# A change to a kernel

A Trainium2 kernel in raw Bass. Each change is traced through the code before it is run; then its result is given, and at the end why.

## The inputs

From the reference program:

~~~python
D_MODEL = 2048
BATCH = 1
SEQ = 256
DEPTH = 2
N_MIXERS = 2
N_HEADS = 16
HEAD_DIM = D_MODEL // N_HEADS
D_FF = 4 * D_MODEL
CONV_WIDTH = 3
Q_BLOCK = 128
N_ATTN_LAYERS = (DEPTH + 1) // 2
N_CONV_LAYERS = DEPTH // 2
N_MOD = 6
DEEPNORM_ALPHA = (2.0 * DEPTH) ** 0.25
DEEPNORM_BETA = (8.0 * DEPTH) ** -0.25
LN_EPS = 1e-5
MOD_INIT_SCALE = 0.1
kernel_name = "hybrid_stickbreak_shortconv_deepnorm_adaln"
_drawn_inputs = setup_inputs
def setup_inputs(seed: int = 0) -> dict:
    key = jax.random.key(seed)
    ks = jax.random.split(key, 20)
    d, f = D_MODEL, D_FF
    nrm = jax.random.normal
    x = nrm(ks[0], (BATCH, SEQ, d), jnp.float32)
    c = nrm(ks[1], (BATCH, d), jnp.float32)
    mod_w = nrm(ks[2], (DEPTH, d, N_MOD * d), jnp.float32) * (d ** -0.5) * MOD_INIT_SCALE
    mod_b = nrm(ks[3], (DEPTH, N_MOD * d), jnp.float32) * 0.01
    ln_g = 1.0 + 0.02 * nrm(ks[4], (DEPTH, 2, d), jnp.float32)
    ln_b = 0.02 * nrm(ks[5], (DEPTH, 2, d), jnp.float32)
    v_col_scale = jnp.concatenate([jnp.ones((2 * d,), jnp.float32),
                                   jnp.full((d,), DEEPNORM_BETA, jnp.float32)])
    attn_w_qkv = nrm(ks[6], (N_ATTN_LAYERS, d, 3 * d), jnp.float32) * (d ** -0.5) * v_col_scale
    attn_w_o = nrm(ks[7], (N_ATTN_LAYERS, d, d), jnp.float32) * (d ** -0.5) * DEEPNORM_BETA
    conv_w_in = nrm(ks[8], (N_CONV_LAYERS, d, 3 * d), jnp.float32) * (d ** -0.5)
    conv_w = nrm(ks[9], (N_CONV_LAYERS, CONV_WIDTH, d), jnp.float32) * (CONV_WIDTH ** -0.5)
    conv_b = nrm(ks[10], (N_CONV_LAYERS, d), jnp.float32) * 0.01
    conv_w_out = nrm(ks[11], (N_CONV_LAYERS, d, d), jnp.float32) * (d ** -0.5) * DEEPNORM_BETA
    mlp_w1 = nrm(ks[12], (DEPTH, d, f), jnp.float32) * (d ** -0.5) * DEEPNORM_BETA
    mlp_b1 = nrm(ks[13], (DEPTH, f), jnp.float32) * 0.01
    mlp_w2 = nrm(ks[14], (DEPTH, f, d), jnp.float32) * (f ** -0.5) * DEEPNORM_BETA
    mlp_b2 = nrm(ks[15], (DEPTH, d), jnp.float32) * 0.01
    return {"x": x, "c": c, "mod_w": mod_w, "mod_b": mod_b, "ln_g": ln_g, "ln_b": ln_b,
            "attn_w_qkv": attn_w_qkv, "attn_w_o": attn_w_o,
            "conv_w_in": conv_w_in, "conv_w": conv_w, "conv_b": conv_b, "conv_w_out": conv_w_out,
            "mlp_w1": mlp_w1, "mlp_b1": mlp_b1, "mlp_w2": mlp_w2, "mlp_b2": mlp_b2}
def setup_inputs(seed=0):
    import zlib
    import numpy as np
    out = dict(_drawn_inputs(seed))
    spreads = {}
    factors = {'mod_b': 5.646, 'conv_b': 8.0, 'mlp_b1': 8.0, 'mlp_b2': 5.372}
    for name, (base, spread) in spreads.items():
        noise = np.random.default_rng([zlib.crc32(name.encode()), seed]).standard_normal(out[name].shape)
        drawn = base * np.exp(spread * noise) if base else spread * noise
        out[name] = __import__('jax').numpy.asarray(drawn.astype(out[name].dtype))
    for name, factor in factors.items():
        out[name] = (out[name] * factor).astype(out[name].dtype)
    return out
~~~

## The kernel

This version passes the check below. Parts that the changes do not touch are left out, as marked.

~~~python
from contextlib import ExitStack
import numpy as np
import concourse.bass as bass
from concourse import mybir
F32 = mybir.dt.float32
F32R = mybir.dt.float32r
ALU = mybir.AluOpType
ACT = mybir.ActivationFunctionType
P = 128
CREDIT_RAW = 8
CREDIT_SPLIT = 4
CREDIT_BANKS = 2
CREDIT_STAGE = 2
SHIFT_M, SCALE_M, GATE_M, SHIFT_F, SCALE_F, GATE_F = range(6)
UNITS = 6
def build_trunk(nc, x, c, mod_w, mod_b, ln_g, ln_b, attn_w_qkv, attn_w_o,
                conv_w_in, conv_w, conv_b, conv_w_out, mlp_w1, mlp_b1, mlp_w2, mlp_b2, out):
    _, T, D = x.shape
    DEPTH = mod_w.shape[0]
    FF = mlp_w1.shape[2]
    KT = D // P
    TT = T // P
    HEADS = KT
    GC = 512
    GT = GC // P
    NCH = 8
    CK = KT // NCH
    NG = D // GC
    FC = FF // D
# ... lines 30 to 37 left out
    W_O = 3 * NG
    W_MLP = [W_O + NG, 0]
    W_CIN = W_MLP[0] + 2 * NG * FC
    W_COUT = W_CIN + 3 * NG
    W_MLP[1] = W_COUT + NG
    W_END = W_MLP[1] + 2 * NG * FC
    W_TAIL = [W_O, W_CIN - NG, W_COUT, W_END - NG]
# ... lines 45 to 49 left out
    UNIT_GROUPS = ([W_MLP[0] + f * 2 * NG + g for f in range(FC) for g in range(NG)]
                   + [W_CIN + i for i in range(3 * NG)]
                   + [W_MLP[1] + f * 2 * NG + g for f in range(FC) for g in range(NG)])
    QUADS = P // 32
    SWAP_DMAS = 16 * QUADS
    QUARTERS = KT // GT
# ... lines 56 to 61 left out
    CHUNKS = [(v, jj) for v, (_, _, jjs) in enumerate(VISITS) for jj in jjs]
    LAST_CHUNK = {v: n for n, (v, _) in enumerate(CHUNKS)}
    N_VISITS = len(VISITS)
    QC = QKV * PART_CH
    BANK0 = N_VISITS - W_O
    def goes_on(v):
        return LEADING <= v < 2 * LEADING or QKV + LEADING <= v < N_VISITS
    MODT = UNITS * KT
    RING = 5
    WIDE = 2 * GC
    WT = WIDE // P
    HALVES = D // WIDE
    UNIT_ORDER = [GATE_M, SHIFT_F, SCALE_F, GATE_F, UNITS + SHIFT_M, UNITS + SCALE_M, UNITS + SHIFT_F,
                  UNITS + SCALE_F, UNITS + GATE_M, UNITS + GATE_F]
    GATES = [GATE_M, GATE_F, UNITS + GATE_M, UNITS + GATE_F]
    STARTS = QUARTERS + 1
    N_BLOCKS = STARTS + HALVES * len(UNIT_ORDER)
    PAIRS = KT // 2
    START_TILES = 2 * PAIRS
    PART_OPS = 2 * PAIRS + 1
    def start_tiles(b):
        return slice(b * GT // 2, (b + 1) * GT // 2) if b < 2 else slice((b - 1) * GT, b * GT)
    def unit_of(b):
# ... lines 85 to 90 stand in the diff
        return max(i for i in range(b) if is_gate(i))
    def gates_split(b):
# ... lines 93 to 98 stand in the diff
        if i < START_TILES:
            return i // PAIRS * PART_OPS + 2 * (i % PAIRS + 1)
        return 2 * PART_OPS + i - START_TILES + 1
    def tile_loaded(i):
        return 16 * sum(2 if s < START_TILES else 1 for s in range(i % RING, i + 1, RING))
    def block_chained(b):
        return PART_OPS * (b + 1) if b < 2 else chained(KT * b - 1)
    AHEAD = 4
# ... lines 107 to 111 left out
    N_HEAD_TILES = sum(HEAD_TILES.values())
# ... lines 113 to 116 left out
    SUMS_AFTER = {18: 2, 38: 3, 52: 4, 69: 5, 82: 6, 92: 7, N_HEADS + 3: 9, N_HEADS + 20: 10}
    WRITE_AFTER = {20: 2, 42: 3, 56: 4, 73: 5, 86: 6, 96: 7, N_HEADS + 7: 9, N_HEADS + 26: 10}
# ... lines 119 to 129 left out
    def h_highs(n, t, q):
        return n * TT * NG + H_HIGH_ORDER.index((t, q)) + 1
    def h_lows(n, t, q):
        return n * TT * NG + H_LOW_ORDER.index((t, q)) + 1
    def room_for_tiles(n):
        w, j = divmod(n - SLOTS, NCH)
        if w == W_MLP[0] + 1 or w == W_CIN + 1 or w == W_MLP[1] + 1 or W_CIN + NG <= w < W_COUT and j not in (1, 3, 5):
# ... lines 137 to 145 stand in the diff
        room = sum(room_for_tiles(n) for n in range(n0, n1))
        assert last - first <= room
        for n in range(n0, n1):
            spread += room_for_tiles(n) * (last - first)
# ... lines 150 to 157 stand in the diff
    TILE_AT = [TILES_FIRST]
    for n in range(N_CHUNKS):
        TILE_AT.append(TILE_AT[-1] + TILES_OF[n] + (N_HEAD_TILES if n == N_HEADS - 1 else 0))
    assert TILE_AT[-1] == (N_BLOCKS - 1) * KT
    V_C, V_MODB, V_LNG = 0, KT, KT + DEPTH * MODT
    V_LNB = V_LNG + LNS * KT
    V_CW = V_LNB + LNS * KT
    V_CB = V_CW + 3 * KT
    V_B1 = V_CB + KT
    V_ALL = V_B1 + DEPTH * FF // P
    ctx = ExitStack()
    with ctx:
        def sb(name, shape, dt=F32):
            return ctx.enter_context(nc.sbuf_tensor(name, shape, dt))
        def sem(name):
            return ctx.enter_context(nc.semaphore(name))
        with ExitStack() as early:
            q_t = early.enter_context(nc.sbuf_tensor("q_t", [P, KT, T], F32))
            k_t = early.enter_context(nc.sbuf_tensor("k_t", [P, KT, T], F32))
            v_tok = early.enter_context(nc.sbuf_tensor("v_tok", [P, TT, D], F32))
            early.enter_context(nc.sbuf_tensor("under_res", [P, TT, D], F32))
        with ExitStack() as early:
            early.enter_context(nc.sbuf_tensor("under_hid", [P, 2, KT, T], F32R))
            spare_high = early.enter_context(nc.sbuf_tensor("spare_high", [P, SPARES, CK, GC], F32R))
            spare_low = early.enter_context(nc.sbuf_tensor("spare_low", [P, SPARES, CK, GC], F32R))
        hid_high = sb("hid_high", [P, KT, T], F32R)
        hid_low = sb("hid_low", [P, KT, T], F32R)
        y = sb("y", [P, KT, T])
        res = sb("res", [P, TT, D])
        h_high = sb("h_high", [P, KT, T], F32R)
        h_low = sb("h_low", [P, KT, T], F32R)
        raw = sb("raw", [P, NCH, CK, GC])
        w_high = sb("w_high", [P, SLOTS, CK, GC], F32R)
        w_low = sb("w_low", [P, SLOTS, CK, GC], F32R)
        mod_raw = sb("mod_raw", [P, RING, WIDE])
        mod_acc = sb("mod_acc", [P, 2, WIDE])
        gate_row = sb("gate_row", [P, D])
        stage = sb("stage", [P, 2, GT, T])
        with ExitStack() as before_tails:
            masked = before_tails.enter_context(nc.sbuf_tensor("masked", [P, P], F32R))
        gated = sb("gated", [P, GT, T + 2])
        ZC = T + P
# ... lines 200 to 206 stand in the diff
        vrow = sig_rows[:, 0:5 * P].rearrange("p (b n) -> p b n", b=5)
        vec = sb("vec", [P, V_ALL])
        mod = sb("mod", [P, DEPTH * MODT])
        cond = sb("cond", [P, 2, KT])
        coef = sb("coef", [P, LNS - 1, 3, KT])
        coef0 = sb("coef0", [P, KT])
        ident = sb("ident", [P, P])
        ones = sb("ones", [P, P], F32R)
        neg_ones = sb("neg_ones", [P, P])
# ... lines 216 to 221 stand in the diff
        BY_PE = 2
        root_diag = stage[:, 0, 0, 0:P]
        bank = [ctx.enter_context(nc.psum_tensor(f"bank{i}", [P, 512], F32)) for i in range(8)]
        mod_ps = bank[4]
        z_ps = [bank[(5, 6, 7, 0)[s % 4]] for s in range(HEADS - 1)] + [bank[4]]
        o_ps = [bank[2][:, 0:T], bank[3][:, 0:T]]
        x_ps = [bank[5], bank[6], bank[7], bank[4]]
# ... lines 229 to 240 left out
        H0_PIECES = [sum(len(h0_pieces(i)) for i in range(b + 1)) for b in range(STARTS)]
# ... lines 242 to 248 left out
        gate_in = sem("gate_in")
# ... lines 250 to 257 left out
        banks_free = sem("banks_free")
# ... lines 259 to 263 left out
        lifted = sem("lifted")
        pads = sem("pads")
        hidden_high = sem("hidden_high")
        squared = sem("squared")
        mod_chain = sem("mod_chain")
        gate_upper = sem("gate_upper")
        gate_split = sem("gate_split")
        mod_sums = sem("mod_sums")
# ... lines 272 to 277 stand in the diff
        cond_dve = sem("cond_dve")
        coefs = sem("coefs")
        h_act = sem("h_act")
        h0_high = sem("h0_high")
        h0_done = sem("h0_done")
        att_z, att_act, att_l = sem("att_z"), sem("att_act"), sem("att_l")
        att_sp, att_cum = sem("att_sp"), sem("att_cum")
        att_a, att_o = sem("att_a"), sem("att_o")
# ... lines 286 to 317 left out
        g_last, b_last = mod_rows_flat[:, 0:D], mod_rows_flat[:, D:2 * D]
        END = W_END - NG + NG - 1
        LAST = [w + NG - 1 for w in W_TAIL[:LNS - 1]]
        FIRST = [w + NG for w in W_TAIL[:LNS - 1]]
# ... lines 322 to 338 left out
            if n // NCH == END and n % NCH < SLOTS:
                halves = [t[:, :, :].rearrange("p k t -> p (k t)").rearrange("p (s c n) -> p s c n", s=SLOTS, c=CK)
                          for t in (h_high, h_low)]
                return halves[0][:, n % SLOTS], halves[1][:, n % SLOTS]
            slot = slot_of(n)
            if slot >= SLOTS:
                return spare_high[:, slot - SLOTS], spare_low[:, slot - SLOTS]
            return w_high[:, slot], w_low[:, slot]
# ... lines 347 to 352 stand in the diff
        feat = flat(stage[:, 1]).rearrange("p (a n s) -> p n a s", a=QUADS, s=32)
        def feat_of(m):
            return feat_quads[:, :, m * T // QUADS:(m + 1) * T // QUADS]
        def turned_h(q):
            return sig_rows[:, q * GC:(q + 1) * GC].rearrange("p (m t) -> p m t", m=GT)
        def cols(g):
            return slice(g * GC, (g + 1) * GC)
        def toks(t):
            return slice(t * P, (t + 1) * P)
        block = ctx.enter_context(nc.Block())
        @block.sync
        def _(sp_):
            mod_units = mod_rows[0].rearrange("p k (u n) -> p k u n", n=D)
            def weights(w):
                if w < W_MLP[0]:
                    return wo_rows, 0, (w - W_O) * GC
                if W_CIN <= w < W_COUT:
                    n, g = divmod(w - W_CIN, NG)
                    return cin_rows, 0, (1, 2, 0)[n] * D + g * GC
                if W_COUT <= w < W_MLP[1]:
                    return cout_rows, 0, (w - W_COUT) * GC
                layer = int(w >= W_MLP[1])
                f, g = divmod(w - W_MLP[layer], 2 * NG)
                if g < NG:
                    return w1_rows[layer], 0, f * D + g * GC
                return w2_rows[layer], f * KT, (g - NG) * GC
            def load_chunk(n):
                if n < N_O:
# ... lines 381 to 383 left out
                    src = qkv_rows[:, k:k + CK, g * GC:(g + 1) * GC]
                else:
                    rows, k0, col = weights(n // NCH)
                    k = k0 + CK * (n % NCH)
                    src = rows[:, k:k + CK, col:col + GC]
                sp_.wait_ge(raw_used, n + 1)
                sp_.dma_start(raw[:, n % NCH, :, :], src).then_inc(raw_in[n % NCH], 16)
            def load_tiles(i0, i1):
                for i in range(i0, i1):
                    b, k = divmod(i, KT)
                    if i >= RING:
                        sp_.wait_ge(mod_chain, chained(i - RING))
                    if b == 0:
                        part, pair = divmod(i, PAIRS)
                        part_cols = slice(part * GC // 2, (part + 1) * GC // 2)
                        for a in range(2):
                            sp_.dma_start(mod_raw[:, i % RING, a * GC:(a + 1) * GC].rearrange("p (u n) -> p u n", u=2),
                                          mod_units[:, 2 * pair + a, 0:2, part_cols]).then_inc(mod_in[i % RING], 16)
                    elif b < QUARTERS:
                        sp_.dma_start(mod_raw[:, i % RING, :].rearrange("p (a n) -> p a n", a=2),
                                      mod_units[:, k, 0:2, b * GC:(b + 1) * GC]).then_inc(mod_in[i % RING], 16)
                    else:
                        unit, half = unit_of(b + 1)
                        col = unit % UNITS * D + half * WIDE
                        sp_.dma_start(mod_raw[:, i % RING, :], mod_rows[unit // UNITS][:, k, col:col + WIDE]
# ... lines 409 to 411 left out
            sp_.dma_start(res[:, :, 0:GC], x_rows[:, :, 0:GC]).then_inc(x_in, 16)
# ... lines 413 to 417 left out
            for n in range(FIRST_STEP, N_HEADS + AHEAD):
                load_chunk(n)
                if n == X_LOAD:
                    sp_.dma_start(res[:, :, GC:D], x_rows[:, :, GC:D]).then_inc(x_in, 16)
# ... lines 422 to 428 left out
            load_tiles(TILE_AT[N_HEADS], TILE_AT[N_HEADS + AHEAD])
            def swap_quads(u):
                i = u - U_CIN
                if 0 < i <= NG:
                    sp_.wait_ge(y_copied, i)
                else:
                    sp_.wait_ge(post_done, CREDIT_STAGE + (u if i <= 0 else u - NG))
# ... lines 436 to 441 stand in the diff
            for n in range(N_HEADS + 2 * AHEAD, N_CHUNKS):
                load_chunk(n)
                upto = n + behind if n in swap_at else n
                load_tiles(tiles, TILE_AT[upto - AHEAD + 1])
                tiles = max(tiles, TILE_AT[upto - AHEAD + 1])
# ... lines 447 to 452 stand in the diff
                    if t == TT - 1 and q < BY_PE:
                        sp_.wait_ge(out_copied, q + 1)
                    else:
                        sp_.wait_ge(out_done, NG * t + q + 1 - (BY_PE if t == TT - 1 else 0))
                    sp_.dma_start(o_rows[:, t, cols(q)], res[:, t, cols(q)]).then_inc(out_dma, 16)
            sp_.wait_ge(out_dma, 16 * NG * TT)
        @block.gpsimd
        def _(pool):
# ... lines 461 to 478 left out
            def coefficients(n):
                half = n % 2
                g = vec[:, V_LNG + n * KT:V_LNG + (n + 1) * KT]
                b = vec[:, V_LNB + n * KT:V_LNB + (n + 1) * KT]
                k = coef[:, n]
                nl = (n + 1) // 2
                sh = nl * MODT + (SHIFT_M if half else SHIFT_F) * KT
                sc = sh + KT
                step(pool.tensor_scalar(k[:, SC1], mod[:, sc:sc + KT], 1.0, 1.0, ALU.add, ALU.mult))
                step(pool.tensor_tensor(k[:, A_], k[:, SC1], g, ALU.mult))
                step(pool.tensor_tensor(k[:, B_], k[:, SC1], b, ALU.mult))
                step(pool.tensor_tensor(k[:, B_], k[:, B_], mod[:, sh:sh + KT], ALU.add))
            need = [SCALE_F, UNITS + SCALE_M, UNITS + SCALE_F]
            for n in range(LNS - 1):
                pool.wait_ge(mod_done, mods_written(block_of(need[n])))
# ... lines 494 to 499 left out
        def _(act):
            batches = [
                [mod_b[0].rearrange("(k p) -> k p", p=P)],
                [mod_b[1].rearrange("(k p) -> k p", p=P)],
# ... lines 504 to 509 left out
            for b, parts in enumerate(batches):
                row = 0 if b else KT
                for part in parts:
                    n = part.shape[0]
                    act.dma_start(vrow[row:row + n, b, :], part).then_inc(small_in, 16)
                    row += n
            act.nop().then_inc(banks_free, CREDIT_BANKS)
            act.wait_ge(c_turned, 1)
            act.activation(cond[:, 0, :], c_ps, ACT.Exp, scale=-1.0).then_inc(cond_act, 1)
# ... lines 519 to 538 stand in the diff
                    b = GATE_AT[n]
                    act.wait_ge(mod_chain, block_chained(b))
                    if gates_split(b) > 1:
                        act.wait_ge(mod_sums, previous_gate(b) + 1)
                    act.activation(gate_high[:, :], mod_acc[:, b % 2, :], ACT.Copy).then_inc(gate_upper, 1)
                act.wait_ge(raw_in[n % NCH], n // NCH * 16 + 16)
                act.wait_ge(chunk_mult, free_after(n) + 1 + CREDIT_SPLIT)
                act.activation(chunk_slots(n)[0], raw[:, n % NCH], ACT.Copy).then_inc(high_done, 1)
            def highs(w, late=None, first=SLOTS, late_at=SLOTS + 2):
                for j in range(first, NCH):
                    high(w * NCH + j)
                    if late and j == late_at:
                        late()
# ... lines 552 to 571 left out
            def take_out(v):
                act.wait_ge(chunk_mult, LAST_CHUNK[v] + 1 + CREDIT_SPLIT)
                r, g, _ = VISITS[v]
                for src, dst in visit_banks(v):
                    ins = act.activation(dst, src, ACT.Copy,
                                         scale=ZSCALE if r == QUARTERS - 1 and g < NG else 1.0)
                ins.then_inc(parts_out if goes_on(v + 2) else banks_free, 1)
            def put_back(v):
                act.wait_ge(parts_out, sum(goes_on(u) for u in range(2, v + 1)))
                for dst, src in visit_banks(v):
                    ins = act.activation(dst, src, ACT.Copy)
                ins.then_inc(banks_free, 1)
            def make_h0(b):
                act.wait_ge(cond_dve, b + 4)
                act.wait_ge(turned, 5 + max(b, 1))
                for ks, rows in h0_pieces(b):
                    for t in range(ks.start, ks.stop):
                        act.activation(rows[:, t - ks.start, :], x_in_ps(t), ACT.Identity,
                                       scale=coef0[:, t:t + 1], bias=mod[:, t:t + 1]).then_inc(h_act, 1)
# ... lines 591 to 600 left out
            for n in range(1, N_O + SLOTS):
# ... lines 602 to 605 left out
                if n in visit_at:
                    v = visit_at[n]
                    take_out(v)
                    if goes_on(v + 2):
                        put_back(v + 2)
                if n == LEADING + 2:
                    make_h0(1)
                high(n)
# ... lines 614 to 620 stand in the diff
            for s in range(LEAD, HEADS + 2):
                if s < HEADS:
                    soft_log(s)
                attend(s - 2)
                if s >= 4:
                    output_high(s - 4)
            for o in range(HEADS - 2, HEADS):
                output_high(o)
            def make_h(n, t, q):
# ... lines 630 to 633 left out
                elif n:
# ... lines 635 to 653 left out
            def tail(n, before=None):
                w0 = W_TAIL[n]
                for g in range(NG - 1):
                    highs(w0 + g, None if g else before)
                    if n == LNS - 1 and g == 0:
                        act.wait_ge(mod_chain, block_chained(N_BLOCKS - 1))
# ... lines 660 to 688 left out
            def hidden_group(layer, f, g, late):
                highs(f * (2 * NG) + g + W_MLP[layer], late, SLOTS if f or g else NCH, NCH - 1)
# ... lines 691 to 694 left out
            def turned_hidden(layer, f, g):
                act.wait_ge(swapped, SWAP_DMAS * (f * NG + U_MLP[layer] + g + 1))
                b1 = V_B1 + layer * (FF // P)
                for m in range(GT):
                    at = f * KT + g * GT + b1 + m
                    ins = act.activation(feat_of(m), feat_of(m), ACT.Relu, bias=vec[:, at:at + 1])
# ... lines 701 to 704 left out
                if f == 0 and g == NG // 2:
                    act.wait_ge(res_done, 2 * TT * HALVES * (2 * layer + 1))
                act.activation(by_quads(hid_high[:, g * GT:(g + 1) * GT, :]), feat, ACT.Copy).then_inc(hidden_high, 1)
            def mlp(layer):
                for f in range(FC):
                    for g in range(NG):
                        hidden_group(layer, f, g, (lambda: turned_hidden(layer, f, g - 1)) if g else None)
                        if f == 0:
                            load_later(2 * layer, g)
                    if f < FC - 1:
                        for g in range(NG):
                            highs(f * (2 * NG) + g + W_MLP[layer] + NG,
                                  None if g else lambda: last_turned(layer, f))
                tail(2 * layer + 1, lambda: turned_hidden(layer, FC - 1, NG - 1))
            tail(0)
            mlp(0)
            def turned_conv(i):
                act.wait_ge(swapped, SWAP_DMAS * (U_CIN + i + 1))
# ... lines 723 to 730 stand in the diff
            act.wait_ge(ln_chain, 5 * (n * TT + t) + 5)
            act.activation(root_diag, ident[:], ACT.Identity, scale=roots[:, t, 1:2]).then_inc(diag_done, 1)
            for q in range(BY_PE):
                act.wait_ge(out_mult, q + 1)
                act.activation(res[:, t, cols(q)], bank[4 + q][:, :], ACT.Copy).then_inc(out_copied, 1)
        @block.vector
        def _(dve):
# ... lines 738 to 740 left out
            dve.tensor_scalar(cond[:, 0, :], cond[:, 0, :], 1.0, None, ALU.add).then_inc(cond_dve, 1)
# ... lines 742 to 746 left out
            def add_tiles(i0, i1):
                for i in range(i0, i1):
# ... lines 749 to 751 left out
                    if b == 0:
                        part, pair = divmod(i, PAIRS)
                        sums = [mod_acc[:, part, 0:GC], mod_acc[:, part, GC:WIDE]]
                        for a in range(2):
                            k = 2 * pair + a
                            if pair == 0:
                                dve.tensor_scalar(sums[a], rows[:, a * GC:(a + 1) * GC], cond[:, 1, k:k + 1], None,
                                                  ALU.mult).then_inc(mod_chain, 1)
                            else:
                                dve.wait_ge(mod_chain, chained(i - 1) - 1 + a)
                                dve.scalar_tensor_tensor(out=sums[a], in0=rows[:, a * GC:(a + 1) * GC],
                                                         scalar=cond[:, 1, k:k + 1], in1=sums[a],
                                                         op0=ALU.mult, op1=ALU.add).then_inc(mod_chain, 1)
                        if pair == PAIRS - 1:
                            dve.wait_ge(mod_chain, chained(i))
                            dve.tensor_tensor(sums[0], sums[0], sums[1], ALU.add).then_inc(mod_chain, 1)
                        continue
                    acc = mod_acc[:, (b + 1) % 2, :]
                    if k == 0:
                        dve.tensor_scalar(acc, rows, cond[:, 1, k:k + 1], None, ALU.mult).then_inc(mod_chain, 1)
                    else:
                        dve.wait_ge(mod_chain, chained(i - 1))
                        dve.scalar_tensor_tensor(out=acc, in0=rows, scalar=cond[:, 1, k:k + 1], in1=acc,
                                                 op0=ALU.mult, op1=ALU.add).then_inc(mod_chain, 1)
            def write_block(b):
                dve.wait_ge(mod_sums, b + 1)
                if not is_gate(b) and b > 1:
                    for i, ps in enumerate(turned_sums(b)):
                        dve.tensor_reduce(sums[:, i * GT:(i + 1) * GT], ps[:, :].rearrange("p (m n) -> p m n", m=GT),
                                          mybir.AxisListType.X, ALU.add).then_inc(mod_reduced, 1)
                    dve.wait_ge(mod_reduced, 2 * reduced(b))
                if b < STARTS:
# ... lines 784 to 786 left out
                    for part, unit in ((0, SHIFT_M), (1, SCALE_M)):
                        t = unit * KT + ks.start
                        dve.tensor_tensor(mod[:, t:t + n], (sums if b > 1 else mod_ps)[:, n * part:n * (part + 1)],
                                          vec[:, V_MODB + t:V_MODB + t + n], ALU.add).then_inc(mod_done, 1)
                    dve.wait_ge(mod_done, 2 * (b + 1))
                    dve.tensor_scalar(coef0[:, ks], mod[:, t:t + n], 1.0, 1.0, ALU.add, ALU.mult
                                      ).then_inc(cond_dve, 1)
                    return
                unit, half = unit_of(b)
                if is_gate(b):
                    dve.wait_ge(gate_in, 16 * (GATES.index(unit) + 1))
                    for i in range(2):
                        row = gate_row[:, half * WIDE + i * GC:half * WIDE + (i + 1) * GC]
                        dve.tensor_tensor(row, row, gate_ps[i][:, :], ALU.add).then_inc(gate_done, 1)
                    return
# ... lines 802 to 807 stand in the diff
                    dve.wait_ge(h0_high, H0_PIECES[b] - len(pieces) + i + 1)
                    dve.tensor_tensor(h_low[:, ks, :], rows, h_high[:, ks, :].bitcast(F32), ALU.subtract
                                      ).then_inc(h0_done, 1)
            def low(n):
                dve.wait_ge(high_done, n + 1)
                high, low_ = chunk_slots(n)
                dve.tensor_tensor(low_, raw[:, n % NCH], high.bitcast(F32), ALU.subtract).then_inc(raw_used, 1)
            def step(n):
                low(n)
                if n in GATE_AT:
                    b = GATE_AT[n]
                    dve.wait_ge(gate_upper, gates_split(b))
                    dve.tensor_tensor(gate_low[:, :], mod_acc[:, b % 2, :], gate_high[:, :].bitcast(F32), ALU.subtract
                                      ).then_inc(gate_split, 1)
# ... lines 822 to 827 stand in the diff
                for j in range(first, SLOTS + NCH):
                    if between and j == NCH:
                        between()
                    step(w * NCH + j)
                    if late and j == late_at:
                        late()
                    if each:
                        each(j - SLOTS)
# ... lines 836 to 847 left out
            def softplus(s):
# ... lines 849 to 851 left out
                dve.scalar_tensor_tensor(out=sp[s % 3], in0=z_ps[s][:, 0:ZC], scalar=0.0,
                                         in1=soft[s % 2], op0=ALU.max, op1=ALU.add).then_inc(att_sp, 1)
# ... lines 854 to 865 left out
                                      ALU.subtract).then_inc(att_lo, 1)
                if s == HEADS_WRITE:
                    write_block(HEADS_BLOCK)
                add_tiles(head_tile, head_tile + HEAD_TILES.get(s, 0))
                head_tile += HEAD_TILES.get(s, 0)
            def take(n, g, t):
                w = W_TAIL[n] + g
                if g == NG - 1 and t == 0:
# ... lines 874 to 880 stand in the diff
                    ins.then_inc(ln_tmp, 1)
                    dve.wait_ge(ln_tmp, n * NG + g + 1)
                else:
                    ins.then_inc(banks_free, 1)
                    dve.wait_ge(banks_free, BANK0 + CREDIT_BANKS + w + 1)
                rows = res[:, t, cols(g)]
                if n % 2 == 0:
                    ins = dve.scalar_tensor_tensor(out=rows, in0=rows, scalar=ALPHA, in1=scaled[:, t, :],
                                                   op0=ALU.mult, op1=ALU.add)
                else:
                    ins = dve.tensor_tensor(rows, rows, scaled[:, t, :], ALU.add)
# ... lines 892 to 897 left out
            def variance(n, t):
# ... lines 899 to 902 left out
                dve.tensor_scalar(roots[:, t, 0:1], moments[:, t, 1:2], EPS, 1.0, ALU.add, ALU.mult
                                  ).then_inc(ln_chain, 1)
                dve.wait_ge(ln_chain, first + 2)
            def newton(n, t):
# ... lines 907 to 912 left out
                dve.tensor_scalar(a, a, -0.5, 1.5, ALU.mult, ALU.add).then_inc(ln_chain, 1)
# ... lines 914 to 924 left out
            def residual(n, i):
                rows = res[:, i // HALVES % TT, i % HALVES * WIDE:(i % HALVES + 1) * WIDE]
                part = slice(i % HALVES * WIDE, (i % HALVES + 1) * WIDE)
                dve.wait_ge(rows_in, 32 * (n + 1))
                dve.wait_ge(xn_turned, (n + 1) * TT * NG)
                if i < TT * HALVES:
                    ins = dve.tensor_tensor(rows, rows, g_row[:, part], ALU.mult)
                else:
                    dve.wait_ge(res_done, 2 * TT * HALVES * n + i - TT * HALVES + 1)
                    ins = dve.tensor_tensor(rows, rows, b_row[:, part], ALU.add)
                ins.then_inc(res_done, 1)
            def tail(n, before=None):
                w0 = W_TAIL[n]
# ... lines 938 to 974 left out
            def turn_quads(u):
# ... lines 976 to 979 left out
                for t in range(TT):
                    ins = dve.transpose(turned_quads.rearrange("p c (m t s) -> p t m c s", m=GT, t=TT)[:, t],
                                        bank[2 * (u % 2) + t][:, :].rearrange("p (m s c) -> p m c s", m=GT, c=QUADS))
                ins.then_inc(banks_free, 1)
            def turned_hidden(layer, f, g):
                dve.wait_ge(hidden_high, f * NG + g + layer * NG * FC + 1)
                high = hid_high[:, g * GT:(g + 1) * GT, :].bitcast(F32)
                dve.tensor_tensor(by_quads(hid_low[:, g * GT:(g + 1) * GT, :]), feat, by_quads(high), ALU.subtract
# ... lines 988 to 994 stand in the diff
                                             in1=y_tok[:, t, cols(g)], op0=ALU.add, op1=ALU.mult
                                             ).then_inc(pre_tmp, 1)
                    dve.wait_ge(pre_tmp, (layer * NG + g) * TT + t + 1)
                    dve.scalar_tensor_tensor(out=rows, in0=rows, scalar=ALPHA, in1=scaled[:, t, :],
                                             op0=ALU.mult, op1=ALU.add)
            def up_group(layer, f, g):
                late = (lambda: turned_hidden(layer, f, g - 1)) if g else None
# ... lines 1002 to 1006 left out
                steps(f * (2 * NG) + g + W_MLP[layer], None, late, SLOTS + 4, each, SLOTS if f or g else NCH)
                turn_quads(U_MLP[layer] + f * NG + g)
            def down_group(layer, f, g):
# ... lines 1010 to 1013 left out
                for t in range(TT):
                    yt = y_tok[:, t, cols(g)]
                    ins = dve.tensor_tensor(yt, yt, bank[2 * (g % 2) + t][:, :], ALU.add)
                ins.then_inc(banks_free, 1)
# ... lines 1018 to 1026 left out
            def turned_conv(i):
# ... lines 1028 to 1045 left out
                for m in range(GT):
                    ins = dve.tensor_tensor(gated[:, m, 2:T + 2].rearrange("p (t a s) -> p t a s", t=TT, a=QUADS),
                                            feat[:, m * TT:(m + 1) * TT],
                                            y[:, g * GT + m, :].rearrange("p (t a s) -> p t a s", t=TT, a=QUADS),
# ... lines 1050 to 1052 left out
                for tap in (2, 1, 0):
                    for m in range(GT):
# ... lines 1055 to 1057 left out
                        src = gated[:, m, tap:tap + T]
                        dve.wait_ge(conv_step, g * steps_ + (1 if tap == 2 else 1 + (1 - tap) * GT + m + 1))
                        if tap == 2:
                            dve.tensor_scalar(yt, src, vec[:, at:at + 1], vec[:, cb:cb + 1], ALU.mult,
                                              ALU.add).then_inc(conv_step, 1)
                        else:
                            ins = dve.scalar_tensor_tensor(out=yt, in0=src, scalar=vec[:, at:at + 1], in1=yt,
                                                           op0=ALU.mult, op1=ALU.add)
# ... lines 1066 to 1068 left out
            for i in range(3 * NG):
                steps(W_CIN + i, None, (lambda: turned_conv(i - 1)) if i else None, SLOTS + 2,
# ... lines 1071 to 1076 left out
            for t in range(TT):
# ... lines 1078 to 1081 left out
                for q in range(NG):
# ... lines 1083 to 1090 left out
                    dve.scalar_tensor_tensor(out=rows, in0=rows, scalar=r, in1=b_last[:, cols(q)],
                                             op0=ALU.mult, op1=ALU.add).then_inc(out_done, 1)
        @block.tensor
        def _(pe):
# ... lines 1095 to 1101 left out
            for b, n in enumerate(rows):
# ... lines 1103 to 1138 left out
            def sum_mod(b):
                acc = mod_acc[:, b % 2, :]
                if is_gate(b):
                    pe.wait_ge(gate_split, gates_split(b))
                else:
                    pe.wait_ge(mod_chain, block_chained(b))
                if is_gate(b):
                    for i in range(2):
                        pe.matmul(gate_ps[i][:, :], ones[:], gate_high[:, cols(i)], start=True, stop=False)
                        ins = pe.matmul(gate_ps[i][:, :], ones[:], gate_low[:, cols(i)], start=False, stop=True)
                elif b > 1:
                    for t in range(WT):
                        dst = turned_sums(b)[t // GT][:, t % GT * P:(t % GT + 1) * P]
                        ins = pe.transpose(dst, acc[:, t * P:(t + 1) * P], ident[:])
                else:
                    for t in range(WT // 2):
# ... lines 1155 to 1157 left out
            def sum_after(n):
                if n in SUMS_AFTER:
                    sum_mod(SUMS_AFTER[n])
            pe.wait_ge(consts, 8)
            def scores(s):
# ... lines 1163 to 1165 left out
                elif s >= 4:
# ... lines 1167 to 1174 left out
            def sums(a):
# ... lines 1176 to 1181 left out
            def output(o):
                dst = o_ps[o % 2]
                if o == 0:
                    pe.wait_ge(banks_free, BANK0 + CREDIT_BANKS + W_O)
# ... lines 1186 to 1193 left out
            for n, (v, jj) in enumerate(CHUNKS):
                r, g, jjs = VISITS[v]
                if jj == jjs[0]:
                    pe.wait_ge(banks_free, v + 1)
# ... lines 1198 to 1215 left out
                if n in SCORES_AT:
                    if SCORES_AT[n] == LEAD - 1:
                        sums(0)
                        pe.wait_ge(mod_reduced, 2 * reduced(HEADS_BLOCK - 1))
                    scores(SCORES_AT[n])
            pe.wait_ge(banks_free, BANK0 + CREDIT_BANKS + W_O - 1)
# ... lines 1222 to 1229 left out
            def group(w, par, high, low, ready=None, ready_high=None):
                pe.wait_ge(banks_free, w + BANK0 + 1)
# ... lines 1232 to 1252 left out
            def last_group(n, par, high, low, ready=None):
                w = W_TAIL[n] + NG - 1
                pe.wait_ge(banks_free, w + BANK0 + 1)
# ... lines 1256 to 1280 left out
            def first_group(n):
                w = W_TAIL[n] + NG
                pe.wait_ge(banks_free, w + BANK0 + 1)
                for t in range(TT):
                    for j in range(SLOTS):
# ... lines 1286 to 1289 left out
                        elif j == SLOTS - 2:
# ... lines 1291 to 1295 left out
            def heads(s):
                if s < HEADS:
                    scores(s)
                if s < HEADS + 2:
                    sums(s - 2)
# ... lines 1301 to 1311 left out
            def tail(n, high, low, ready, first_ready, ready_high=None):
                w0 = W_TAIL[n]
# ... lines 1314 to 1335 left out
            for i in range(1, 3 * NG):
                group(W_CIN + i, i % 2, h_high, h_low)
# ... lines 1338 to 1351 left out
_INS = ["x", "c", "mod_w", "mod_b", "ln_g", "ln_b", "attn_w_qkv", "attn_w_o", "conv_w_in", "conv_w",
        "conv_b", "conv_w_out", "mlp_w1", "mlp_b1", "mlp_w2", "mlp_b2"]
def kernel(**inputs):
# ... lines 1355 to 1358 left out
    for name in _INS:
        a = np.ascontiguousarray(inputs[name])
        arrays[f"in_{name}"] = a
        args.append(nc.dram_tensor(f"in_{name}", a.shape, mybir.dt.from_np(a.dtype), kind="ExternalInput").ap())
    shape = inputs["x"].shape
    out = nc.dram_tensor("out", shape, F32, kind="ExternalOutput").ap()
# ... lines 1365 to 1367 left out
~~~

## The check

Each version is built for the chip and then run in the instruction-level simulator with its race detector on. The run must end, and the outputs must be finite and agree with the reference within bounds. A version can fail by a data race, a semaphore race, a deadlock, NaN or inf, wrong values, a read of memory that it has not written, or a refusal by the build. The simulator fills memory that was never written with NaN and refuses most reads of bytes that still belong to an earlier tile.

## Change 1, to the kernel above

~~~diff
--- before.py
+++ after.py
@@ -85,6 +85,7 @@
         return UNIT_ORDER[(b - STARTS) // HALVES], (b - STARTS) % HALVES
     def block_of(unit, half=HALVES - 1):
         return STARTS + HALVES * UNIT_ORDER.index(unit) + half
+    TURNED = STARTS + HALVES * UNIT_ORDER.index(GATE_F)
     def is_gate(b):
         return b >= STARTS and unit_of(b)[0] in GATES
     def previous_gate(b):
@@ -93,6 +94,8 @@
         return sum(is_gate(i) for i in range(b + 1))
     def reduced(b):
         return sum(not is_gate(i) for i in range(2, b + 1))
+    def gates_turned(b):
+        return sum(is_gate(i) for i in range(TURNED, b + 1))
     def mods_written(b):
         return 2 * STARTS + sum(not is_gate(i) for i in range(STARTS, b + 1))
     def chained(i):
@@ -137,9 +140,10 @@
             return 0
         return int(w not in UNIT_GROUPS or W_CIN <= w < W_COUT or j < NCH - 3)
     TILES_OF = [tiles_early(n) for n in range(N_MLP0)]
+    TURN_AT, PART_AT, FOLD_AT, MOD_AT, LINE_AT, ROW_AT = {}, {}, {}, {}, {}, {}
     done = TILES_FIRST + N_HEAD_TILES + sum(TILES_OF)
     for n0, n1, b1 in ((N_MLP0 + 2 * NCH + 4, W_TAIL[1] * NCH + 20, block_of(UNITS + SCALE_F)),
-                       (W_CIN * NCH + 2 * NCH + 4, W_COUT * NCH - 2, block_of(UNITS + GATE_M)),
+                       (W_CIN * NCH + 2 * NCH + 4, W_COUT * NCH - 10, block_of(UNITS + GATE_M)),
                        (W_MLP[1] * NCH + 2 * NCH + 4, W_MLP[1] * NCH + 160, block_of(UNITS + GATE_F))):
         first, last, spread = done, b1 * KT, 0
         TILES_OF += [0] * (n0 - len(TILES_OF))
@@ -150,8 +154,10 @@
             TILES_OF.append(spread // room - done + first)
             done += TILES_OF[n]
             if TILES_OF[n] and done % KT == 0:
-                late = 3 if is_gate(done // KT) else 0
-                SUMS_AFTER[n + late], WRITE_AFTER[n + late + 4] = done // KT, done // KT
+                b = done // KT
+                TURN_AT[n], PART_AT[n + 1], FOLD_AT[n + 2 + NCH], MOD_AT[n + 6] = b, b, b, b
+                if is_gate(b):
+                    LINE_AT[n + 7 + NCH], ROW_AT[n + 9 + NCH] = b, b
         assert done == last
     TILES_OF += [0] * (N_CHUNKS - len(TILES_OF))
     GATE_AT = {n: b for n, b in SUMS_AFTER.items() if is_gate(b)}
@@ -200,7 +206,9 @@
         sig_rows = stage[:, :, :, :].rearrange("p a g t -> p (a g t)")
         soft = [sig_rows[:, i * ZC:(i + 1) * ZC] for i in range(2)]
         sp = [sig_rows[:, (2 + i) * ZC:(3 + i) * ZC] for i in range(3)]
-        gate_high = sb("gate_high", [P, WIDE], F32R)
+        with ExitStack() as before_mlp:
+            gate_high = before_mlp.enter_context(nc.sbuf_tensor("gate_high", [P, WIDE], F32R))
+        turned_parts = sb("turned_parts", [P, WIDE])
         with ExitStack() as before_heads:
             gate_low = before_heads.enter_context(nc.sbuf_tensor("gate_low", [P, WIDE], F32R))
         probs = sb("probs", [P, 3, ZC])
@@ -216,6 +224,10 @@
         neg_tri = sb("neg_tri", [P, P], F32R)
         stats = sb("stats", [P, TT, NG, 6])
         sums = sb("sums", [P, WT])
+        part_sums = sb("part_sums", [P, QUADS * WT])
+        folded = sb("folded", [P, QUADS, WT])
+        gate_cols = sb("gate_cols", [P, WT])
+        gate_bias = sb("gate_bias", [P, len(GATES) - 1, HALVES, WT])
         moments = sb("moments", [P, TT, 2])
         roots = sb("roots", [P, TT, 3])
         SC1, A_, B_ = range(3)
@@ -272,6 +284,13 @@
         mod_reduced = sem("mod_reduced")
         mod_done = sem("mod_done")
         gate_done = sem("gate_done")
+        mod_turned = sem("mod_turned")
+        parts_summed = sem("parts_summed")
+        fold_in = sem("fold_in")
+        fold_used = sem("fold_used")
+        gate_formed = sem("gate_formed")
+        line_out = sem("line_out")
+        gate_rows = sem("gate_rows")
         turned = sem("turned")
         turned_out = sem("turned_out")
         cond_act = sem("cond_act")
@@ -347,6 +366,7 @@
         y_tok = flat(y[:, :, :]).rearrange("p (t d) -> p t d", t=TT)
         turned_quads = flat(stage[:, 0]).rearrange("p (c n) -> p c n", c=QUADS)
         feat_quads = flat(stage[:, 1]).rearrange("p (a n) -> p a n", a=QUADS)
+        gate_lines = nc.dram_tensor("gate_lines", (HALVES * (len(GATES) - 1), WIDE), F32, kind="Internal").ap()
         scaled = flat(gated[:, :, :])[:, 0:TT * GC].rearrange("p (t n) -> p t n", t=TT)
         def by_quads(t):
             return flat(t).rearrange("p (n a s) -> p n a s", a=QUADS, s=32)
@@ -436,6 +456,23 @@
                 sp_.wait_ge(banks_free, UNIT_GROUPS[u] + BANK0 + CREDIT_BANKS + 1)
                 for a in range(QUADS):
                     sp_.dma_start(feat_quads[:, a, :], turned_quads[32 * a:32 * (a + 1)]).then_inc(swapped, 16)
+            def fold_sums(b):
+                i = b - TURNED
+                sp_.wait_ge(parts_summed, i + 1)
+                if i:
+                    sp_.wait_ge(fold_used, i)
+                for a in range(QUADS):
+                    sp_.dma_start(folded[:, a, :], part_sums[32 * a:32 * (a + 1)]).then_inc(fold_in, 16)
+            def write_line(b):
+                i = gates_turned(b) - 1
+                sp_.wait_ge(gate_formed, i + 1)
+                sp_.dma_start(gate_lines[i].rearrange("(q m) -> q m", m=WT), gate_cols[:, :]).then_inc(line_out, 16)
+            def load_row(b):
+                i = gates_turned(b) - 1
+                sp_.wait_ge(line_out, 16 * (i + 1))
+                sp_.wait_ge(banks_free, BANK0 + CREDIT_BANKS + W_TAIL[i // HALVES] + NG)
+                sp_.dma_start(gate_row[:, i % HALVES * WIDE:(i % HALVES + 1) * WIDE],
+                              gate_lines[i].partition_broadcast(P)).then_inc(gate_rows, 16)
             behind = 2
             swap_at = {(w + 1) * NCH + SLOTS - 1 + NCH - behind: u for u, w in enumerate(UNIT_GROUPS)}
             tiles = TILE_AT[N_HEADS + AHEAD]
@@ -447,6 +484,12 @@
                 if n in swap_at:
                     assert tiles - RING <= TILE_AT[n + behind + 1 - NCH]
                     swap_quads(swap_at[n])
+                if n in FOLD_AT:
+                    fold_sums(FOLD_AT[n])
+                if n in LINE_AT:
+                    write_line(LINE_AT[n])
+                if n in ROW_AT:
+                    load_row(ROW_AT[n])
             o_rows = out[0].rearrange("(t p) d -> p t d", p=P)
             for t in range(TT):
                 for q in range(NG):
@@ -519,20 +562,22 @@
             act.wait_ge(turned, 5)
             act.activation(vec[:, 0:V_CW], bank[7][:, 0:V_CW], ACT.Copy).then_inc(turned_out, 1)
             act.activation(vec[:, V_CW:V_ALL], bank[6][:, 0:V_ALL - V_CW], ACT.Copy).then_inc(turned_out, 1)
-            def load_gate(n):
-                unit = GATES[n]
-                col = unit % UNITS * D
-                act.dma_start(gate_row[:, :], mod_b[unit // UNITS, col:col + D].partition_broadcast(P)
-                              ).then_inc(gate_in, 16)
+            def load_gate_biases():
+                for i, unit in enumerate(GATES):
+                    col = unit % UNITS * D
+                    src = mod_b[unit // UNITS, col:col + D]
+                    if i:
+                        act.dma_start(gate_bias[:, i - 1], src.rearrange("(h q m) -> q h m", h=HALVES, m=WT)
+                                      ).then_inc(gate_in, 16)
+                    else:
+                        act.dma_start(gate_row[:, :], src.partition_broadcast(P)).then_inc(gate_in, 16)
             def load_rows(n, g_dst, b_dst):
                 act.dma_start(g_dst, ln_g[n // 2, n % 2].partition_broadcast(P)).then_inc(rows_in, 16)
                 act.dma_start(b_dst, ln_b[n // 2, n % 2].partition_broadcast(P)).then_inc(rows_in, 16)
             def load_y(layer, t):
                 act.dma_start(y_tok[:, t, :], mlp_b2[layer].partition_broadcast(P)).then_inc(y_in, 16)
             def load_later(n, g):
-                if g == 1:
-                    load_gate(n + 1)
-                elif n % 2 == 0 and g == 2:
+                if n % 2 == 0 and g == 2:
                     load_y(n // 2, 0)
             def high(n):
                 if n in GATE_AT:
@@ -614,7 +659,7 @@
                 if n % QC == QC - 1 and n // QC + 1 < QUARTERS:
                     make_h0(n // QC + 2)
                 if n == QC:
-                    load_gate(0)
+                    load_gate_biases()
             def output_high(o):
                 act.wait_ge(att_o, o + 1)
                 act.activation(h_high[:, o, :], o_ps[o % 2], ACT.Copy).then_inc(att_hi, 1)
@@ -723,8 +768,6 @@
                 act.activation(by_quads(y[:, i * GT:(i + 1) * GT, :]), feat, ACT.Copy).then_inc(y_copied, 1)
             for i in range(3 * NG):
                 highs(W_CIN + i, (lambda: turned_conv(i - 1)) if 0 < i <= NG else None, SLOTS if i else NCH)
-                if i < NG:
-                    load_later(1, i)
             tail(2)
             mlp(1)
             n, t = LNS - 1, TT - 1
@@ -802,6 +845,41 @@
                 t = unit * KT + half * WT
                 dve.tensor_tensor(mod[:, t:t + WT], sums[:, 0:WT], vec[:, V_MODB + t:V_MODB + t + WT],
                                   ALU.add).then_inc(mod_done, 1)
+            def turn_sums(b):
+                cols_ = mod_acc[:, b % 2, :]
+                if is_gate(b):
+                    cols_ = cols_.rearrange("p (j c m) -> p c m j", c=QUADS, m=WT)
+                else:
+                    cols_ = cols_.rearrange("p (m j c) -> p c m j", c=QUADS, m=WT)
+                dve.wait_ge(mod_chain, block_chained(b))
+                dve.transpose(turned_parts[:, :].rearrange("p (c m j) -> p c m j", c=QUADS, m=WT), cols_
+                              ).then_inc(mod_turned, 1)
+            def sum_parts(b):
+                dve.wait_ge(mod_turned, b - TURNED + 1)
+                dve.tensor_reduce(part_sums[:, :], turned_parts[:, :].rearrange("p (n j) -> p n j", j=32),
+                                  mybir.AxisListType.X, ALU.add).then_inc(parts_summed, 1)
+            def finish_sums(b):
+                i = b - TURNED
+                unit, half = unit_of(b)
+                dve.wait_ge(fold_in, 16 * QUADS * (i + 1))
+                dve.tensor_reduce(sums[:, 0:WT], folded[:, :, :].rearrange("p a m -> p m a"),
+                                  mybir.AxisListType.X, ALU.add).then_inc(fold_used, 1)
+                dve.wait_ge(fold_used, i + 1)
+                if is_gate(b):
+                    dve.wait_ge(gate_in, 16 * len(GATES))
+                    if gates_turned(b) > 1:
+                        dve.wait_ge(line_out, 16 * (gates_turned(b) - 1))
+                    dve.tensor_tensor(gate_cols[:, :], sums[:, 0:WT], gate_bias[:, GATES.index(unit) - 1, half],
+                                      ALU.add).then_inc(gate_formed, 1)
+                    return
+                t = unit * KT + half * WT
+                dve.tensor_tensor(mod[:, t:t + WT], sums[:, 0:WT], vec[:, V_MODB + t:V_MODB + t + WT],
+                                  ALU.add).then_inc(mod_done, 1)
+            def gate_ready(n):
+                if n:
+                    dve.wait_ge(gate_rows, 16 * HALVES * n)
+                else:
+                    dve.wait_ge(gate_done, 2 * HALVES)
             def low_h0(b):
                 pieces = h0_pieces(b)
                 for i, (ks, rows) in enumerate(pieces):
@@ -822,6 +900,12 @@
                 if n in WRITE_AFTER:
                     write_block(WRITE_AFTER[n])
                 add_tiles(TILE_AT[n], TILE_AT[n] + TILES_OF[n])
+                if n in TURN_AT:
+                    turn_sums(TURN_AT[n])
+                if n in PART_AT:
+                    sum_parts(PART_AT[n])
+                if n in MOD_AT:
+                    finish_sums(MOD_AT[n])
                 if n % QC == QC - 1 and n // QC + 1 < QUARTERS:
                     low_h0(n // QC + 2)
             def steps(w, between=None, late=None, late_at=SLOTS, each=None, first=SLOTS):
@@ -874,7 +958,7 @@
                     dve.wait_ge(half_mult, n + 1)
                 else:
                     dve.wait_ge(chunk_mult, w * NCH + CREDIT_SPLIT + NCH)
-                dve.wait_ge(gate_done, 2 * HALVES * (n + 1))
+                gate_ready(n)
                 ins = dve.scalar_tensor_tensor(out=scaled[:, t, :], in0=gate_row[:, cols(g)], scalar=1.0,
                                                in1=bank[2 * (g % 2) + t][:, :], op0=ALU.add, op1=ALU.mult)
                 if t == 0:
@@ -988,7 +1072,7 @@
                                   ).then_inc(post_done, 1)
             def gather(layer, g):
                 n = 2 * layer + 1
-                dve.wait_ge(gate_done, 2 * HALVES * (n + 1))
+                gate_ready(n)
                 for t in range(TT):
                     rows = res[:, t, cols(g)]
                     dve.scalar_tensor_tensor(out=scaled[:, t, :], in0=gate_row[:, cols(g)], scalar=1.0,
~~~

### Trace

1. The diff, hunk by hunk.
   - Helpers: adds `TURNED` and `gates_turned`.
   - Schedule: six new dicts `TURN_AT` to `ROW_AT`. The second window ends at `W_COUT * NCH - 10`. Blocks of the three windows leave `SUMS_AFTER` and `WRITE_AFTER`.
   - SBUF: `gate_high` moves into a closed stack and `turned_parts` follows it. Adds `part_sums`, `folded`, `gate_cols`, `gate_bias`.
   - Semaphores: seven added, `mod_turned` to `gate_rows`.
   - DRAM: `gate_lines`, 6 rows of 1024.
   - Sync: `fold_sums`, `write_line`, `load_row` and their calls.
   - ScalarE: `load_gate_biases` issues four DMAs on `gate_in` at `n == QC`. The later `load_gate` calls go.
   - VectorE: `turn_sums`, `sum_parts`, `finish_sums`, `gate_ready` and their calls. The two `gate_done` waits in `take` and `gather` become `gate_ready(n)`.

2. Constants. NG=4, KT=16, QUARTERS=4, STARTS=5, FC=4, WT=8, and W_O=12, W_MLP=[16, 64], W_CIN=48, W_COUT=60, W_END=96. GATE_M is blocks 5 and 6, GATE_F 11 and 12, the second layer's gates 21, 22 and 23, 24. `TURNED` = 5 + 2·3 = 11. The explicit `SUMS_AFTER` entries stop at block 10, so the PE path keeps blocks up to 10 and the new path takes those from 11.

3. Does the shorter second window still hold its 32 tiles? SLOTS is 4, from the view of `h_high` (4096 elements in slots of 1024). n runs 404 to 469, so n−4 runs 400 to 465. Groups 50 and 51 give 8 each, groups 52 to 57 give 3 each, and group 58 gives j=1 only: 16+18+1 = 35. The assert `last - first <= room` holds. At most one tile falls in a step, so each block end is met once.

4. Space. Six 16384-byte tensors make 98304; `raw` 32768, the two weight tensors 32768, `mod_raw` 20480, and `mod_acc`, `gate_row` and `stage` 8192 each give 208896. `gated` 4128, `gate_high` 4096 and `probs` 4608 give 221728. `vec` 2112, `mod` 768, `cond` 128, `coef` 576, `coef0` 64, four 512-byte squares, `stats` 192, `sums` 32, `moments` 16 and `roots` 24 give 227688. The new tensors add 128+128+32+192 = 480, so 228168 against the 229376 bytes of 224 KiB. `turned_parts` sits on `gate_high`'s 4096 bytes. That fits, if nearly the full 224 KiB is available, which the old total already needs.

5. Can `turned_parts` overwrite live `gate_high`? The last users are gate block 6's split and matmuls. `write_block(6)` on VectorE waits `mod_sums` at 7, after those matmuls, and stands at step 86. The first `turn_sums` is past step 148 on the same queue.

6. The layout. The transpose puts column j of quad a on partition 32a+j, with the 32 addends innermost; `sum_parts` gives index (c, m). `folded[:, a, :]` takes `part_sums[32 * a:32 * (a + 1)]` in linear order: 32j+8c+m becomes partition 4j+c, element m. For a gate the column is 32j+8c+m = 8p+m, matching `"(q m) -> q m"` and the bias view. For other units it is 128m+4j+c = 128m+p, matching `mod`. Source and destination shapes differ, 32×32 against 128×8, but both hold 1024 elements; the swap DMA relies on the same kind of regrouping.

7. Reuse of `part_sums`, `folded` and `gate_cols`. `sum_parts(b+1)` comes at least 16 steps after that of b, and `finish_sums(b)` has by then waited `fold_in` at the full 64·(i+1). `folded` is rewritten only after `sp_.wait_ge(fold_used, i)`. `gate_cols` is rewritten after `line_out` reaches 16 per earlier line. All three are covered.

8. Can the sync queue stall the fold? At sync index n+10, `load_chunk` needs VectorE's `low(n+2)`, and `sum_parts` ran at n+1. The tile loads there reach steps up to n+6, or n+8 at a swap; going back RING=5 tiles needs steps up to n+3. A swap at index 8w+18 needs `turn_quads` before step 8w+12, while `finish_sums` is at 8w+14. The line at n+15 follows `gate_formed` at n+6. No cycle appears.

9. Is `gate_row` replaced too early? Block 11's row waits `BANK0 + CREDIT_BANKS + 12 + 4`, which the last `take` of tail 0 raises. Blocks 21 and 22 use 44+4, and 23 and 24 use 60+4. `gate_ready(n)` waits 32n, which is both halves. The next pair of row loads follows the bank release after those reads, so `gate_rows` has no foreign increments in flight.

10. Now `gate_in`. Formerly one DMA at `n == QC` raised it, and each further `load_gate` came a tail later. The new code issues, back to back on the ScalarE queue, `act.dma_start(gate_row[:, :], ...)` and three `gate_bias` loads, each `.then_inc(gate_in, 16)` with no wait among them. The total becomes 64.

11. Which waits look at it? `finish_sums` waits `16 * len(GATES)` = 64, which is sound. The unchanged gate branch of `write_block` runs at steps 73 and 86 for blocks 5 and 6: `dve.wait_ge(gate_in, 16 * (GATES.index(unit) + 1))`. For GATE_M the index is 0, so it waits for 16 while 64 are outstanding. It then reads and rewrites `gate_row`.

12. Does one queue make the first DMA finish first? No. The Trainium skill's page on DMA says that completion is not FIFO per issuing engine, that a DMA's 16 is the sum of increments from engines that end independently, and that two DMAs in flight sharing one semaphore let a wait be met by the other's early completions. Here 16 can be reached from `gate_bias` increments while part of the `gate_row` broadcast is still landing.

13. Does another printed wait close it? `write_block` waits `mod_sums` at b+1, which speaks of the PE sums and not of this load. Many steps lie between `QC` and 73, so in simulated time all four have probably landed and the values would come out right; that is timing and not an order. The sibling code avoids such waits: `raw_in` and `mod_in` have one semaphore per slot, while `swapped` and `rows_in` are awaited at whole totals.

14. Weighing. The fold, line and row paths close. The remaining fault is structural and exists on every schedule: the wait at 16 on `gate_in` can be met by increments of any of four unordered DMAs. It is met at step 73, before any of the new reduction code runs. The unordered access to `gate_row` is the data side of the same fault, behind the semaphore. The forecast is a semaphore race on `gate_in`. The doubt is whether the detector credits DMAs of one queue with an order.

Verdict before the run: it fails with a semaphore race (chance of passing: 22 in 100).

### Result

The version failed with a semaphore race.

~~~text
SemaphoreRace: DVE (I-6779) waits for semaphore $104 gate_in >= 16, which can be met by Activation (I-2988) (incremented it to 16) and also by Activation (I-2991) (incremented it to 64): on hardware the wait may pass after either.
~~~

## Why change 1 failed

Another version passed the same check. Against the failing version:

~~~diff
--- before.py
+++ after.py
@@ -284,6 +284,7 @@
         mod_reduced = sem("mod_reduced")
         mod_done = sem("mod_done")
         gate_done = sem("gate_done")
+        biases_in = sem("biases_in")
         mod_turned = sem("mod_turned")
         parts_summed = sem("parts_summed")
         fold_in = sem("fold_in")
@@ -568,7 +569,7 @@
                     src = mod_b[unit // UNITS, col:col + D]
                     if i:
                         act.dma_start(gate_bias[:, i - 1], src.rearrange("(h q m) -> q h m", h=HALVES, m=WT)
-                                      ).then_inc(gate_in, 16)
+                                      ).then_inc(biases_in, 16)
                     else:
                         act.dma_start(gate_row[:, :], src.partition_broadcast(P)).then_inc(gate_in, 16)
             def load_rows(n, g_dst, b_dst):
@@ -866,7 +867,7 @@
                                   mybir.AxisListType.X, ALU.add).then_inc(fold_used, 1)
                 dve.wait_ge(fold_used, i + 1)
                 if is_gate(b):
-                    dve.wait_ge(gate_in, 16 * len(GATES))
+                    dve.wait_ge(biases_in, 16 * (len(GATES) - 1))
                     if gates_turned(b) > 1:
                         dve.wait_ge(line_out, 16 * (gates_turned(b) - 1))
                     dve.tensor_tensor(gate_cols[:, :], sums[:, 0:WT], gate_bias[:, GATES.index(unit) - 1, half],
~~~

`load_gate_biases` issues four DMAs back to back on the ScalarE queue: the `gate_row` broadcast for `GATE_M` and three `gate_bias` loads. All raise `gate_in` by 16, with no wait between them. The old gate branch of `write_block` still waits `16 * (GATES.index(unit) + 1)`, which is 16 for `GATE_M`, and then reads and rewrites `gate_row`.

The message names a VectorE wait for 16 that Activation I-2988 (to 16) and Activation I-2991 (to 64) can both meet. That the wait is the one in `write_block` is likely: it is the only printed `gate_in` wait that comes to 16.

The rule stands in the message and in the Trainium skill's DMA page: completion is not FIFO per issuing engine, a DMA's 16 is made of increments from engines that finish independently, and DMAs in flight on one semaphore can fill each other's count.

The repair sends the bias loads to `biases_in` and waits there for `16 * (len(GATES) - 1)`, 48, the whole total. That leaves one DMA on `gate_in`, so 16 means the row has landed. This is a cure.

On a chip VectorE could add onto a partly landed `gate_row`, so harm is possible by the skill page; not run.

In the kernel before the change, `load_gate` raised `gate_in` one DMA at a time, the later ones from `load_later`, a tail apart.

The trace in hindsight. The forecast was right. Steps 10 to 12 decided it: four unordered increments of `gate_in`, and a wait at 16.

Step 8 has a false index: "A swap at index 8w+18". The key of `swap_at` is `(w + 1) * NCH + SLOTS - 1 + NCH - behind`, which with NCH 8, SLOTS 4 and `behind` 2 is 8w+17. A fold at that index has its `finish_sums` at 8w+13, still after the `turn_quads` that stands before step 8w+12, so the step's conclusion holds. The bank waits of step 9, 12+4, 44+4 and 60+4, recount correctly. The waits 16, 64 and 48 recount too.

Step 4 rests on shapes partly left out. Step 8 uses left-out tile tables. The result settles step 14's doubt for this wait: the detector does not take these DMAs of one queue to raise `gate_in` in order.

To carry over. When loads that were issued far apart are gathered into one burst on one semaphore, check every wait on it: one below the whole total no longer says which DMA has landed, unless the increments that it does not count are ordered after it or after those that it counts.
